# A change to a kernel

A Trainium2 kernel in raw Bass. Each change is traced through the code before it is run; then its result is given, and at the end why.

## The inputs

From the reference program:

~~~python
D_MODEL = 1024
BATCH = 1
SEQ = 256
DEPTH = 2
CONV_WIDTH = 512
CONV_GROUPS = 8
CONV_K = 3
MLA_HEADS = 8
MLA_Q_LORA = 256
MLA_KV_LORA = 128
MLA_NOPE = 64
MLA_ROPE = 32
MLA_V = 64
MLA_QK = MLA_NOPE + MLA_ROPE
ROPE_THETA = 10000.0
DIL_PATTERNS = ((128, 1), (512, 4), (2048, 16))
DIL_GROUPS = len(DIL_PATTERNS)
DIL_HEADS = 8
DIL_HEAD_DIM = 64
DIL_WIDTH = DIL_HEADS * DIL_HEAD_DIM
N_BRANCH = 3
Q_BLOCK = 128
EPS = 1e-6
SPLIT_SIZES = ((CONV_WIDTH,) * 4
               + (MLA_Q_LORA, MLA_KV_LORA, MLA_ROPE, MLA_HEADS * MLA_V)
               + (DIL_GROUPS * DIL_WIDTH,) * 3 + (DIL_WIDTH,)
               + (N_BRANCH * D_MODEL,))
SPLIT_POINTS = tuple(int(v) for v in np.cumsum(SPLIT_SIZES)[:-1])
N_IN = int(sum(SPLIT_SIZES))
DEPTH_2 = 1
CTX_LEN = 256
GRID_W = 64
HEAD_DIM = 64
GQA_HEADS = 8
GQA_KV_HEADS = 2
GQA_GROUP = GQA_HEADS // GQA_KV_HEADS
DIFF_HEADS = 4
DIFF_V_DIM = 2 * HEAD_DIM
MIX_WIDTH = GQA_HEADS * HEAD_DIM + DIFF_HEADS * DIFF_V_DIM
def setup_inputs(seed=0):
    out = dict(first_inputs(seed))
    for name, value in second_inputs(seed + 1).items():
        if name != "x":
            out[name + "_2"] = value
    return out
def setup_inputs(seed=0):
    import zlib
    import numpy as np
    out = dict(_drawn_inputs(seed))
    spreads = {}
    factors = {'conv_b': 3.55,
     'q_a_norm_g': 8.0,
     'kv_a_norm_g': 8.0,
     'mla_q_norm_g': 7.841,
     'mla_k_norm_g': 7.309,
     'dil_q_norm_g': 8.0,
     'dil_k_norm_g': 6.934,
     'g_attn_2': 4.295,
     'gqa_q_norm_2': 8.0,
     'gqa_k_norm_2': 8.0,
     'diff_subln_2': 22.935,
     'b_router_2': 42.808,
     'b_in_2': 52.11,
     'b_out_2': 64.0,
     'g_ffn_2': 7.562}
    for name, (base, spread) in spreads.items():
        noise = np.random.default_rng([zlib.crc32(name.encode()), seed]).standard_normal(out[name].shape)
        drawn = base * np.exp(spread * noise) if base else spread * noise
        out[name] = jnp.asarray(drawn.astype(out[name].dtype))
    for name, factor in factors.items():
        out[name] = (out[name] * factor).astype(out[name].dtype)
    return out
~~~

## The kernel

This version passes the check below. Parts that the changes do not touch are left out, as marked.

~~~python
from contextlib import ExitStack
import concourse.bass as bass
from concourse import mybir
F32 = mybir.dt.float32
F32R = mybir.dt.float32r
I32 = mybir.dt.int32
ALU = mybir.AluOpType
ACT = mybir.ActivationFunctionType
AX = mybir.AxisListType
P = 128
T = 256
TT = T // P
D = 1024
DC = D // P
LAYERS = 2
EPS = 1e-6
W = 512
HALF = 64
MQK, MROPE, MHEADS = 96, 32, 8
GROUPS, DHEADS = 3, 8
# ... lines 21 to 25 left out
LRING = 2
PARTS = 3
RING = 4
# ... lines 29 to 37 left out
ADA_LOAD = {2: 1, 4: 2, 6: 3, 8: 4, 10: 5, 12: 6, 13: 7}
UNITS = [("ada", None, (0,))]
# ... lines 40 to 44 left out
for n_, (kind, who) in enumerate(LONG):
# ... lines 46 to 50 left out
PREP = len(UNITS)
# ... lines 52 to 56 left out
FILL = len(UNITS)
UNITS += [("merge", 22 + b, (p, b)) for b in range(3) for p in range(4)]
MERGED = len(UNITS)
UNITS += [("out", 25 + n, (n, p)) for n in range(2) for p in range(2)]
NU = len(UNITS)
NT = 28
# ... lines 63 to 65 left out
NQ = 4 * len(SPLIT)
QUARTER = {u: 4 * i for i, (_, u) in enumerate(SPLIT)}
NQ_PREP, NQ_FILL, NQ_MERGED = QUARTER[PREP], QUARTER[FILL], QUARTER[MERGED]
assert NQ % PARTS == 0
NUSED = 3 * (NQ - NQ_MERGED + NQ_FILL) // 4
BANKS = 4
SHORT = [u for u, x in enumerate(UNITS) if x[0] in ("ada", "mq", "mkv")]
BANK = [BANKS + SHORT.index(u) % 2 if u in SHORT else (u - sum(v < u for v in SHORT)) % BANKS for u in range(NU)]
PER_BANK = (NU - len(SHORT)) // BANKS
# ... lines 75 to 86 left out
QN = 6
JOBS = [("mla", h) for h in range(MHEADS)] + [("dil", h, t) for h in range(DHEADS) for t in range(TT)]
NJ = len(JOBS)
ROUNDS = []
for job in JOBS:
# ... lines 92 to 103 left out
NM = NJ + 1
NTR = NN + NR
NS = NJ + 1
# ... lines 107 to 135 left out
PAIRS = NEXP // 2
LAYER_PARAMS = dict(norm_g=DC, b_gate=3 * DC, conv_w=12, conv_b=4, q_a=2, kv_a=1, dil_q=3, dil_k=3,
# ... lines 138 to 144 stand in the diff
    for name, n in widths.items():
        out[name] = (at, n)
        at += n
    return out, at
# ... lines 149 to 155 stand in the diff
          w_o, w_ada, w_qkv, w_o2, e_in, eb_in, e_out, eb_out, out, sizes=None, debug=None):
    PER = sizes or CHAINED
    with ExitStack() as ctx:
        def sb(name, shape, dt=F32):
            return ctx.enter_context(nc.sbuf_tensor(name, shape, dt))
        def sem(name):
            return ctx.enter_context(nc.semaphore(name))
        with ExitStack() as before_block:
# ... lines 164 to 166 left out
            w_hi = early("w_hi", [P, PARTS, 2, W], F32R)
            w_lo = early("w_lo", [P, PARTS, 2, W], F32R)
            h_lo = early("h_lo", [P, DC, T], F32R)
# ... lines 170 to 188 stand in the diff
        w_uq_sb = upper[:, 4 * W:4 * W + 2 * 768].rearrange("p (c n) -> p c n", c=2)
        w_ukv_sb = upper[:, 4 * W + 2 * 768:4 * W + 2 * 768 + D]
# ... lines 191 to 194 left out
        top = [0]
        def take(*shape):
            n = 1
            for s in shape:
                n *= s
            v = space[:, top[0]:top[0] + n]
            top[0] += n
            if len(shape) == 2:
                return v.rearrange("p (a b) -> p a b", b=shape[1])
            if len(shape) == 3:
                return v.rearrange("p (a b c) -> p a b c", b=shape[1], c=shape[2])
            return v
        ssum = take(8)
        var = take(8)
# ... lines 209 to 218 stand in the diff
        dqT = take(12, T)
        dkT = take(12, T)
        dv = take(TT, 3 * W)
        assert top[0] == LATENT_AT
# ... lines 223 to 228 left out
        y_hi = [latent_r[:, 0:4, :], latent_r[:, 8:12, :], h_hi[:, 4:8, :]]
        y_lo = [latent_r[:, 4:8, :], latent_r[:, 12:16, :], h_lo[:, 4:8, :]]
        qn = [turned[:, 0, :], turned[:, 1, :], conv.rearrange("p c t -> p (c t)")[:, W:2 * W],
              yC.rearrange("p c t -> p (c t)")[:, 0:W], yC.rearrange("p c t -> p (c t)")[:, W:2 * W],
              yB.rearrange("p c t -> p (c t)")[:, W:2 * W]]
        assert len(qn) == QN
# ... lines 235 to 241 stand in the diff
        brsx = take(T)
        ctx_x = take(DC, T)
        assert top[0] <= phase0 + TT * MROPE + 24 * T
# ... lines 245 to 247 left out
        hc = take(DC, T)
# ... lines 249 to 256 left out
        mix = ctx_x
        gs = take(2, DC)
# ... lines 259 to 265 stand in the diff
        xs = take(DC, P)
        onehot = take(2, SLOTS)
# ... lines 268 to 292 left out
        jt2 = space[:, jt_at:jt_at + MAXJOBS * 96].rearrange("p (a b) -> p a b", b=96)
        jobe = take(MAXJOBS)
# ... lines 295 to 311 stand in the diff
        mixed = ctx.enter_context(nc.psum_tensor("mixed", [P, W], F32))
        loaded = sem("loaded")
        par_loaded = sem("par_loaded")
# ... lines 315 to 320 stand in the diff
        stream_ready = sem("stream_ready")
        stream_hi = sem("stream_hi")
# ... lines 323 to 325 left out
        squared = sem("squared")
        hready = sem("hready")
        unit_done = sem("unit_done")
        bank_free = [sem(f"bank_free{i}") for i in range(BANKS + 2)]
        scored = sem("scored")
        score_free = sem("score_free")
# ... lines 332 to 349 left out
        asked = sem("asked")
        bpar_loaded = sem("bpar_loaded")
        ctanh = sem("ctanh")
        silu_ready = sem("silu_ready")
        bsquared = sem("bsquared")
# ... lines 355 to 403 left out
        def free_of(u):
            return bank_free[BANK[u]]
        def freed(l, u):
            return l * sum(b == BANK[u] for b in BANK) + sum(b == BANK[u] for b in BANK[:u]) + 2
        def done(l, u):
            return (l + 1) * NU + u + 1
# ... lines 410 to 429 left out
        SCORE0, FLIP0, MIXED0 = LAYERS * NS, LAYERS * NTR, LAYERS * NM
# ... lines 431 to 436 left out
        def score_left(s):
            s1 = s - S_JOBS
            alone = not 1 <= s1 < 2 * AHEADS
            return SCORE0 + s + (1 if alone else 0)
        def half_of(j):
            return j % 2 if BJOBS[j][0] == "gqa" else 0
        def block_sync(sp):
# ... lines 444 to 460 left out
            def expert_tile(we, wo, j):
                if j < 4:
                    src = we.rearrange("(p j r) n -> p j (r n)", p=P, j=4)[:, j, :]
                else:
                    src = wo.rearrange("(b p a) n -> p b (a n)", p=P, b=2)[:, j - 4, :]
# ... lines 466 to 513 left out
        def block_tensor(pe):
            pe.sem_inc(mused, 4)
            def start(u):
                tl = BUNITS[u][1]
                before = LAYERS * 16 * NT // LRING if tl % RING < LRING else 0
                pe.wait_ge(landed[tl % RING], before + 16 * (tl // RING + 1))
# ... lines 520 to 531 stand in the diff
                    start(u)
                b, w8 = place(u)
                if kind == "ada":
                    ins = ada_rows(pe, b, w8, parts)
                    if 1 in parts:
                        ins.then_inc(unit_done, 1)
# ... lines 538 to 540 left out
                if kind in ("qa", "qb"):
                    src, tt = h, t
                else:
                    src, tt = (hc, t) if t < TT else (h, t - TT)
# ... lines 545 to 547 left out
                if 1 in parts:
                    ins.then_inc(unit_done, 1)
            def turn(u):
                r = BTURNED.index(u)
                pe.wait_ge(bqn_ready, r + 1)
                pe.wait_ge(flip_free, FLIP0 + BFLIPS.index(("turn", u)) + 1)
# ... lines 554 to 606 left out
            for j in range(NBJ + 1):
# ... lines 608 to 618 left out
                    bfill()
# ... lines 620 to 626 stand in the diff
                                start=True, stop=True)
            ins.then_inc(scored, 1)
# ... lines 629 to 633 left out
            for part in range(2):
                if part:
                    pe.wait_ge(mix_ready, 1)
                for u in range(BQKV, NBU):
# ... lines 638 to 645 left out
                    if part:
                        ins.then_inc(unit_done, 1)
# ... lines 648 to 654 stand in the diff
            wr = b_("w_router").rearrange("p (c e) -> p c e", c=DC)
# ... lines 656 to 676 left out
            pe.matmul(mixed[:, 64:96], ones, chosen[:, 1, :], start=False, stop=True).then_inc(mixed_done, 1)
# ... lines 678 to 783 left out
            with pe.If(n_jobs > 0):
                with pe.Fori(0, n_jobs) as i:
# ... lines 786 to 795 left out
                    pe.wait_ge(eout_free, i + NEXP + 2)
# ... lines 797 to 809 stand in the diff
            def stream_root(n, s):
                act.wait_ge(bvar, n)
                act.activation(brsx, bvarx, ACT.Sqrt).then_inc(broot, 1)
            stream_root(1, 0)
            stream_root(2, 1)
            def evacuate_block(u):
                kind, _, who = BUNITS[u]
                b = bank[u % BANKS]
                if kind in ("qa", "ka"):
                    n = BNORMED.index(u)
                    act.wait_ge(unit_done, bdone(u))
# ... lines 821 to 823 left out
                    act.activation(bsquare[:, 0:w], b[:, 0:w], ACT.Square).then_inc(bsquares, 1)
                    act.wait_ge(bvaru, n + 1)
                    act.activation(rs, var, ACT.Sqrt).then_inc(brootu, 1)
                elif kind == "vb":
                    act.wait_ge(unit_done, bdone(u))
                    act.activation(vb[:, who[0], :], b[:, :], ACT.Copy).then_inc(bank_free[u % BANKS], 1)
                elif kind == "ada":
                    act.wait_ge(unit_done, bdone(u))
                    act.activation(bmodrow[:, who[0], :], b[:, :], ACT.Copy).then_inc(bank_free[u % BANKS], 1)
            def unturn(u):
# ... lines 834 to 838 left out
                dst = dict(qa=qaT, ka=kaT, qb=qbT, kb=kbT)[kind][:, 0:n, t * P:(t + 1) * P]
# ... lines 840 to 887 left out
            def gathered(n, q):
                act.wait_ge(gathered_half, n)
                src = (flip[:, :], score[:, W:2 * W])[q]
# ... lines 891 to 925 left out
        def block_vector(dve, link, steps, base):
# ... lines 927 to 985 left out
            def evacuate_block(u):
# ... lines 987 to 996 left out
                if kind in ("qa", "ka"):
# ... lines 998 to 1005 left out
                    dst = q if kind == "qa" else kdup.rearrange("p a b -> p (a b)")[:, 0:P]
# ... lines 1007 to 1014 left out
                else:
                    dst = q
# ... lines 1017 to 1130 left out
            iota = c_("iota")
# ... lines 1132 to 1143 left out
            src, s = cand0, 1
            k = 0
            while s < 96:
                dst = cand[:, k % 2, :]
                dve.tensor_copy(dst[:, 0:s], src[:, 0:s])
                link(dve.tensor_tensor(dst[:, s:96], src[:, s:96], src[:, 0:96 - s], ALU.add))
                src, s, k = dst, 2 * s, k + 1
# ... lines 1151 to 1153 left out
            link(dve.tensor_tensor(jt, to(jshape, cand0), to(jshape, c_("job"), 2), ALU.is_equal))
# ... lines 1155 to 1163 left out
            def gates_of(hh, e, where):
                for t in range(TT):
                    quarters = selg[:, t, :].rearrange("p (a s) -> p a s", s=SLOTS)
                    dst = quarters[:, 0::3, :] if hh == 0 else quarters[:, 1:3, :]
# ... lines 1168 to 1228 left out
            dve.wait_ge(scored, SCORE0 + S_FINAL + 1)
            dve.tensor_scalar(bvarx, score[:, 0:T], 1.0 / D, EPS, ALU.mult, ALU.add).then_inc(bvar, 1)
# ... lines 1231 to 1237 left out
                    ins.then_inc(final_ready, 1)
        def columns(weights, a, n):
# ... lines 1240 to 1247 stand in the diff
                    m -= LRING
                layer = l - 1 if n < LRING else l
                split = [u for tl, u in SPLIT if tl == m]
                if split:
                    sp.wait_ge(lo_done, split_count(layer, QUARTER[split[0]] + 3))
                else:
                    sp.wait_ge(unit_done, done(layer, max(u for u, x_ in enumerate(UNITS) if x_[1] == m)))
                sp.sem_inc(asked, 1)
            def tile(l, n, dst, src):
                slot_free(l, n)
                sp.dma_start(dst, src).then_inc(landed[n % LRING], 16)
            def slot(n):
                return ring[:, n % LRING, :].rearrange("p (c n) -> p c n", c=DC)
            for l in range(LAYERS):
# ... lines 1262 to 1291 stand in the diff
                for b in range(BANKS):
                    sp.wait_ge(bank_free[b], LAYERS * PER_BANK + 1)
                sp.dma_start(out, x[:]).then_inc(stored, 16)
                sp.wait_ge(stored, 16)
            else:
# ... lines 1297 to 1304 stand in the diff
                pe.wait_ge(free_of(u), freed(l, u) - 1)
            def unit(l, u):
                kind, tl, who = UNITS[u]
                bank_left(l, u)
                b = bank_of(u)
                if kind == "ada":
                    pe.wait_ge(ada_landed, l * (32 * ADAS) + 16 * (who[0] + 1))
                    ins = ada_rows(pe, b[:, 0:T], ada_sb, (0, 1))
                elif kind == "mq":
                    half, t = who
                    pe.wait_ge(uq_loaded, l * 32 + 32)
# ... lines 1316 to 1318 left out
                elif kind == "mkv":
                    half, t = who
                    ins = pe.matmul(b[:, :], cT[:, 2, t * P:(t + 1) * P], w_ukv_sb[:, half * W:(half + 1) * W],
                                    start=True, stop=True)
                else:
                    p, br = who
                    k = QUARTER[u - p] + p
                    pe.wait_ge(lo_done, split_count(l, k))
                    pe.wait_ge(y_ready, l * 3 + (2, 2, 3)[br])
# ... lines 1328 to 1335 left out
                ins.then_inc(unit_done, 1)
            def quarter(l, u, q):
                kind = UNITS[u][0]
                k = QUARTER[u] + q
                if q == 0:
# ... lines 1341 to 1348 stand in the diff
                    if kind in ("lora", "dq", "dk", "dv"):
                        t = slice(who * P, (who + 1) * P)
                        for i in range(2):
                            c = 2 * q + i
                            for x_, w_ in ((h_hi, w_hi), (h_hi, w_lo), (h_lo, w_hi)):
                                ins = pe.matmul(b[:, 0:n], x_[:, c, t], w_[:, k % PARTS, i, 0:n],
# ... lines 1355 to 1366 left out
                    if q == 3:
                        ins.then_inc(unit_done, 1)
                if q < 3:
                    ins.then_inc(quarter_used, 1)
            def turn(l, u):
# ... lines 1372 to 1375 left out
                src = qn[n % QN]
# ... lines 1377 to 1389 left out
            def scores(l, j):
                pe.wait_ge(score_free, l * NS + j + 2)
                job = JOBS[j]
# ... lines 1393 to 1405 left out
            def values(l, j):
                job = JOBS[j]
# ... lines 1408 to 1412 left out
                for r, cols in enumerate(ROUNDS[j]):
# ... lines 1414 to 1421 left out
                    for i, c in enumerate(cols):
# ... lines 1423 to 1426 left out
                        else:
                            t = job[2]
                            g, kt = c // (t + 1), c % (t + 1)
                            o = mixed[lo:lo + HALF, 0:P]
                            v = dv[:, kt, g * W + hd * HALF:g * W + (hd + 1) * HALF]
# ... lines 1432 to 1445 stand in the diff
                            quarter(l, u, q)
                            if (u, q) in TURN:
                                turn(l, TURN[u, q])
                    elif u - 1 not in QUARTER:
                        if UNITS[u][0] == "mq" and UNITS[u][2] == (0, 0):
# ... lines 1451 to 1454 left out
                for j in range(NJ + 1):
# ... lines 1456 to 1461 left out
                    if j == 0:
                        for b in (BANKS, BANKS + 1):
                            last = max(u for u in range(PREP) if BANK[u] == b)
                            pe.wait_ge(free_of(last), freed(l, last))
# ... lines 1466 to 1469 left out
                for u in range(FILL, MERGED):
                    unit(l, u)
# ... lines 1472 to 1482 stand in the diff
            def squares_of(l, n, src, width):
                act.wait_ge(squares_used, l * NN + n + 1)
                act.activation(square[:, 0:width], src, ACT.Square).then_inc(squares, 1)
            def root(l, n):
                act.wait_ge(var_ready, l * NN + n + 1)
                act.activation(rs, var, ACT.Sqrt).then_inc(rs_ready, 1)
            def unflip(l, n):
# ... lines 1490 to 1498 left out
                elif kind in ("dq", "dk"):
                    g = who[0]
                    dst = (dqT if kind == "dq" else dkT)[:, 4 * g:4 * g + 4, cols]
                    ins = act.activation(dst, v[:, 0:4, :], ACT.Copy,
                                         scale=l_("dil_q" if kind == "dq" else "dil_k", g, 1))
                else:
                    half = who[0]
                    dst = (mqT if kind == "mq" else mkT)[0:MQK, 4 * half:4 * half + 4, cols]
# ... lines 1507 to 1509 left out
            def evacuate(l, u):
# ... lines 1511 to 1514 left out
                if kind == "ada":
                    act.wait_ge(unit_done, done(l, u))
                    half = slice(T * (who[0] % 2), T * (who[0] % 2) + T)
# ... lines 1518 to 1548 left out
            def exp(l, j):
                job = JOBS[j]
# ... lines 1551 to 1567 left out
            def split_to(l, k_end):
                while split[0] < k_end:
                    k = split[0]
                    split[0] += 1
                    m, layer = (k - PARTS, l) if k >= PARTS else (k - PARTS + NQ, l - 1)
                    if NQ_FILL <= m < NQ_MERGED:
                        act.wait_ge(unit_done, done(layer, SPLIT[m // 4][1] + m % 4))
                    elif m % 4 == 3:
                        act.wait_ge(unit_done, done(layer, SPLIT[m // 4][1] + 1))
                    else:
                        act.wait_ge(quarter_used, used_count(layer, m))
                    tl = SPLIT[k // 4][0]
                    q = k % 4
                    if q == 0:
                        act.wait_ge(landed[tl % LRING], l * (16 * NT // LRING) + 16 * (tl // LRING + 1))
                    act.activation(split_part(w_hi, k), raw_part(k), ACT.Copy).then_inc(hi_done, 1)
            def round_branch(l, br):
                if br == 0:
                    act.wait_ge(conv_ready, l + 1)
                elif br == 1:
                    act.wait_ge(scored, l * NS + MHEADS + 1)
                    act.wait_ge(mixed_free, l * NM + MHEADS + 2)
                else:
                    act.wait_ge(unit_done, done(l, FILL - 1))
# ... lines 1592 to 1613 stand in the diff
                        k = QUARTER[u]
                        for q in range(4):
                            split_to(l, k + q + 1 + PARTS)
                            if (u, q) in TURN:
                                unflip(l, NORMED.index(TURN[u, q]))
# ... lines 1619 to 1623 left out
                for j in range(NJ + 1):
# ... lines 1625 to 1628 left out
                    for r in range(len(ROUNDS[j - 1]) if j else 0):
                        if r:
                            unflip_probs(l, j - 1, r)
                        split_to(l, NQ_PREP + sum(QUARTERS[:j]) + r + 1 + PARTS)
                    for u in DONE_IN[j]:
                        evacuate(l, u)
                    split_to(l, NQ_PREP + sum(QUARTERS[:j + 1]) + PARTS)
                    if j in (10, 12):
# ... lines 1637 to 1646 stand in the diff
        def _(pool):
            pool.sem_inc(lo_done, NQ)
            for l in range(LAYERS):
# ... lines 1650 to 1654 left out
        def _(dve):
            steps = [0]
            base = [0]
            def link(ins):
# ... lines 1659 to 1665 stand in the diff
            link(dve.memset(var, 1.0))
            link(dve.memset(silu[:], 0.0))
            dve.wait_ge(ctanh, 1)
# ... lines 1669 to 1674 stand in the diff
                return dve.tensor_scalar(dst, src, 1.0 / n, EPS, ALU.mult, ALU.add)
            def heads(v, n):
                return v.rearrange("p (a b) -> p a b", b=n)
            def rotate(v, cos, sin, n):
# ... lines 1679 to 1684 left out
                dve.tensor_tensor(r1[:, :, 0, :], v[:, :, 1, :], sin[:, :, 0, :].broadcast_to(part), ALU.mult)
# ... lines 1686 to 1694 stand in the diff
                dve.tensor_tensor(y_lo[br], (conv, yB, yC)[br], y_hi[br], ALU.subtract).then_inc(y_ready, 1)
            def normalize(l, u):
                kind, _, who = UNITS[u]
                n = NORMED.index(u)
# ... lines 1699 to 1701 left out
                if kind == "mkv":
                    half = who[0]
                    dve.wait_ge(unit_done, done(l, u))
# ... lines 1705 to 1707 left out
                    dve.tensor_copy(mch[:, :, HALF:MQK], kpe[:, t:t + 1, :].broadcast_to([P, 4, MROPE])).then_inc(copied, 1)
                    dve.tensor_copy(heads(mv[:, t, half * 256:(half + 1) * 256], HALF),
                                    kv[:, :, HALF:P]).then_inc(free_of(u), 1)
# ... lines 1711 to 1739 left out
                else:
                    src = heads(b[:, 0:384], MQK) if kind == "mq" else mc[:, :, :]
# ... lines 1742 to 1751 left out
            def evacuate(l, u):
# ... lines 1753 to 1761 left out
                pair = slice(2 * p, 2 * p + 2)
# ... lines 1763 to 1775 left out
                elif kind == "ab":
# ... lines 1777 to 1784 left out
                    dve.tensor_tensor(conv[:, pair, :], conv[:, pair, :], both, ALU.mult).then_inc(free, 1)
                elif kind == "az":
                    dve.wait_ge(free_of(u - 2), freed(l, u - 2))
                    dve.scalar_tensor_tensor(out=heads(mtmp, T), in0=heads(tanh_z, T), scalar=1.0,
                                             in1=both, op0=ALU.add, op1=ALU.mult).then_inc(free, 1)
                    dve.wait_ge(free, freed(l, u))
# ... lines 1791 to 1796 left out
                elif kind == "merge":
                    br = who[1]
                    gsl = gates[:, DC * br + 2 * p:DC * br + 2 * p + 2, :]
                    total = heads((score[:, 0:W], score[:, W:2 * W], flip[:, :], mixed[:, :])[p], T)
                    dst = total if br == 0 else heads(mtmp, T)
                    dve.scalar_tensor_tensor(out=dst, in0=gsl, scalar=1.0, in1=both, op0=ALU.add,
                                             op1=ALU.mult).then_inc(free, 1)
                    dve.wait_ge(free, freed(l, u))
# ... lines 1805 to 1814 stand in the diff
                                             op0=ALU.mult, op1=ALU.add).then_inc(free, 1)
            def mask(l, j):
                job = JOBS[j]
                dve.wait_ge(scored, l * NS + j + 2)
                pr, st = probs[:, j % 2, :], stat[:, j % 2, :]
                if job[0] == "mla":
                    dve.tensor_tensor(pr[:, 0:384], score[:, 0:384], c_("mask"), ALU.add).then_inc(score_free, 1)
                    dve.wait_ge(score_free, l * NS + j + 3)
# ... lines 1823 to 1825 left out
                else:
# ... lines 1827 to 1834 left out
                    ins.then_inc(score_free, 1)
                    dve.wait_ge(score_free, l * NS + j + 3)
                    link(dve.tensor_reduce(st[:, 0:1], pr[:, 0:3 * n], AX.X, ALU.max))
                    dve.tensor_scalar(st[:, 2:3], st[:, 0:1], -1.0, None, ALU.mult).then_inc(masked, 1)
            def divide(l, j):
                job = JOBS[j]
# ... lines 1841 to 1851 left out
            def gated(l, j):
                job = JOBS[j]
# ... lines 1854 to 1857 left out
                cols = slice(0, T) if job[0] == "mla" else slice(job[2] * P, (job[2] + 1) * P)
                n = T if job[0] == "mla" else P
                dst = y[lo:lo + HALF, hd // 2, cols]
                dve.scalar_tensor_tensor(out=dst, in0=mixed[lo:lo + HALF, 0:n], scalar=0.5, in1=dst,
                                         op0=ALU.mult, op1=ALU.mult).then_inc(mixed_free, 1)
# ... lines 1863 to 1883 stand in the diff
                    if j < NJ:
                        mask(l, j)
# ... lines 1886 to 1900 left out
                dve.wait_ge(free_of(FILL - 1), freed(l, FILL - 1))
                dve.wait_ge(free_of(FILL - 2), freed(l, FILL - 2))
# ... lines 1903 to 1905 left out
            if debug != "layers":
                steps[0] += start + (LAYERS - 1) * PER["layer"]
                base[0] = 0
                block_vector(dve, link, steps, base)
def constants():
    import numpy as np
# ... lines 1912 to 1918 stand in the diff
    out["cosm"] = np.stack([np.cos(ang), np.cos(ang)], axis=2)
    out["sinm"] = np.stack([-np.sin(ang), np.sin(ang)], axis=2)
    query = np.concatenate([np.broadcast_to(p[:, None], (P, P)), np.broadcast_to(p[:, None] + P, (P, T))], axis=1)
    key = np.concatenate([np.arange(P), np.arange(T)])[None, :]
# ... lines 1923 to 1938 left out
def arrange(inputs):
# ... lines 1940 to 1959 left out
    layer_params = np.concatenate([lay[k].reshape(P, LAYERS, -1) for k in LAYER_PARAMS], axis=2)
# ... lines 1961 to 1994 left out
~~~

## The check

Each version is built for the chip and then run in the instruction-level simulator with its race detector on. The run must end, and the outputs must be finite and agree with the reference within bounds. A version can fail by a data race, a semaphore race, a deadlock, NaN or inf, wrong values, a read of memory that it has not written, or a refusal by the build. The simulator fills memory that was never written with NaN and refuses most reads of bytes that still belong to an earlier tile. The race detector takes semaphore waits and drains, with what follows from them, as order. Queue order serves between TensorE's matmuls and transposes, except in the row-tile case below; on another engine it does not order a compute instruction's write after an earlier compute instruction's read, whatever the distance. It also counts as data races, when nothing orders them, two engines on one PSUM bank and 32-partition quadrant, reads included; two matmuls from different row tiles of one tiling mode into one bank and quadrant; and two Pool instructions in which different Q7 cores both read or both write the same 16 partitions, the cores being counted from each operand's start partition. A wait on an engine's compute instruction covers its earlier compute instructions. Most reads of SBUF or PSUM bytes last written under another tensor's name are refused, padding included.

## Change 1, to the kernel above

~~~diff
--- before.py
+++ after.py
@@ -138,7 +138,7 @@
                     mla_q=MQK, mla_k=MQK)
 BLOCK_PARAMS = dict(b_ada=48, g_attn=DC, g_ffn=DC, g_final=DC, subln=1, gqa_q=HALF,
                     gqa_k=HALF, lam=4 * HALF, b_router=NEXP, w_router=DC * NEXP)
-CONSTS = dict(ident=P, ones=P, cosm=2 * 32, sinm=2 * 32, mask=384, dist=GROUPS * 384, iota=2 * P,
+CONSTS = dict(ident=P, cosm=2 * 32, sinm=2 * 32, mask=384, dist=GROUPS * 384, iota=2 * P,
               cosx=2 * 64, sinx=2 * 64, before=P, pick=2, expert=3 * NEXP, start=3 * NEXP, job=MAXJOBS)
 def places(widths):
     at, out = 0, {}
@@ -149,7 +149,7 @@
 LP, NLP = places(LAYER_PARAMS)
 BP, NBP = places(BLOCK_PARAMS)
 CP, NCP = places(CONSTS)
-CHAINED = dict(layer=177, pair=2, job=2)
+CHAINED = dict(layer=176, pair=2, job=2)
 def slope(g, h):
     return 2.0 ** (-8.0 * (g * DHEADS + h + 1) / (GROUPS * DHEADS))
 def build(nc, c_in, xT, ctxT, consts, layer_params, block_params, w_in, w_uq, w_ukv, w_out_a, w_out_b, w_out_c,
@@ -170,19 +170,21 @@
         assert 2 * PARTS * 2 * W + DC * T <= (RING - LRING) * TILE
         ring = sb("ring", [P, MRING, TILE])
         cst = sb("cst", [P, NCP])
+        ones = sb("ones", [P, P])[:]
         cvec = sb("cvec", [P, DC, 2])
         silu = sb("silu", [P, DC, 32])
         mod = sb("mod", [P, 48, 2])
-        par = sb("par", [P, NLP])
+        par = sb("par", [P, LAYERS * NLP])
+        layer_now = [0]
         x = sb("x", [P, DC, T])
         with nc.sbuf_tensor("h_hi", [P, DC, T], F32R) as h_hi:
             pass
         h = sb("h", [P, DC, T])
-        LATENT_AT = 3 * 8 + 2 * 8 + 4 * MQK + 2 * 1024 + 2 * W + TT * MROPE + 24 * T + TT * 3 * W
+        LATENT_AT = 3 * 8 + 2 * 8 + 2 * 1024 + 2 * W + TT * MROPE + 24 * T + TT * 3 * W
         with ExitStack() as before_space:
             before_space.enter_context(nc.sbuf_tensor("before_latent", [P, LATENT_AT], F32))
             latent_r = before_space.enter_context(nc.sbuf_tensor("latent_r", [P, 2 * MHEADS, T], F32R))
-        space = sb("space", [P, 20980])
+        space = sb("space", [P, 20880])
         upper = ring[:, RING:MRING, :].rearrange("p s n -> p (s n)")
         gates = upper[:, 0:3 * DC * T].rearrange("p (c t) -> p c t", t=T)
         modrow = upper[:, 0:4 * W].rearrange("p (a n) -> p a n", n=W)
@@ -209,10 +211,10 @@
         rs = take(8)
         varx, rsx = square[:, 0:T], square[:, T:2 * T]
         stat = take(2, 8)
-        mc = take(4, MQK)
         probs = take(2, 1024)
         turned = take(2, W)
         rope = probs[:, 0, :].rearrange("p (a n) -> p a n", a=2)
+        mc = probs[:, 0, P:P + 4 * MQK].rearrange("p (a n) -> p a n", a=4)
         cT = probs[:, 1, 0:3 * T].rearrange("p (a n) -> p a n", a=3)
         phase0 = top[0]
         kpe = take(TT, MROPE)
@@ -235,7 +237,7 @@
         mtmp = square
         squares_x = merged_x = dv.rearrange("p a b -> p (a b)")[:, 0:DC * T].rearrange("p (c t) -> p c t", t=T)
         normed_x = dkT[:, 0:DC, :]
-        assert top[0] <= 20980, top[0]
+        assert top[0] <= 20880, top[0]
         top[0] = phase0
         bpar = take(NBP)
         bvarx = take(T)
@@ -259,7 +261,7 @@
         kdup = take(2, 2 * HALF)
         lamt = take(2, HALF)
         lam = take(8)
-        assert top[0] <= 20980, top[0]
+        assert top[0] <= 20880, top[0]
         top[0] = phase0 + NBP + 2 * T
         hTM = take(TT, D)
         bin_sb = take(2 * D)
@@ -295,17 +297,18 @@
         jobs_ = take(MAXJOBS)
         posb = take(TT, 1)
         jobi = take(MAXJOBS + 1).bitcast(I32)
-        assert top[0] <= 20980, top[0]
+        assert top[0] <= 20880, top[0]
         def c_(name):
             a, n = CP[name]
             return cst[:, a:a + n]
         def l_(name, i=0, n=None):
             a, m = LP[name]
+            a += layer_now[0] * NLP
             return par[:, a + i:a + i + (n or m)]
         def b_(name, i=0, n=None):
             a, m = BP[name]
             return bpar[:, a + i:a + i + (n or m)]
-        ident, ones = c_("ident"), c_("ones")
+        ident = c_("ident")
         bank = [ctx.enter_context(nc.psum_tensor(f"bank{i}", [P, W], F32)) for i in range(BANKS)]
         score = ctx.enter_context(nc.psum_tensor("score", [P, 2 * W], F32))
         flip = ctx.enter_context(nc.psum_tensor("flip", [P, W], F32))
@@ -315,6 +318,9 @@
         uq_loaded = sem("uq_loaded")
         ada_landed = sem("ada_landed")
         par_ready = sem("par_ready")
+        c_loaded = sem("c_loaded")
+        x_loaded = sem("x_loaded")
+        ones_ready = sem("ones_ready")
         hi_done = sem("hi_done")
         lo_done = sem("lo_done")
         quarter_used = sem("quarter_used")
@@ -520,12 +526,11 @@
                 pe.wait_ge(bank_free[u % BANKS], bfreed(u) - 1)
             def place(u):
                 return bank[u % BANKS], ring[:, BUNITS[u][1] % RING, :].rearrange("p (c n) -> p c n", c=DC)
-            for s, src in ((0, h[:]), (1, hc)):
-                pe.wait_ge(bsquared, s + 1)
-                pe.wait_ge(score_free, score_left(s))
-                for c in range(DC):
-                    ins = pe.matmul(score[:, 0:T], ones, src[:, c, :], start=c == 0, stop=c == DC - 1)
-                ins.then_inc(scored, 1)
+            pe.wait_ge(bsquared, 1)
+            pe.wait_ge(score_free, score_left(1))
+            for c in range(DC):
+                ins = pe.matmul(score[:, 0:T], ones, hc[:, c, :], start=c == 0, stop=c == DC - 1)
+            ins.then_inc(scored, 1)
             def project(u, parts=(0, 1)):
                 kind, _, who = BUNITS[u]
                 if 0 in parts:
@@ -620,7 +625,7 @@
                 for u in BDONE_IN[j - 1] if j else ():
                     if u in BTURNED:
                         turn(u)
-            pe.wait_ge(bsquared, 3)
+            pe.wait_ge(bsquared, 2)
             pe.wait_ge(score_free, score_left(S_SUB))
             for i in range(2):
                 ins = pe.matmul(score[:, i * W:(i + 1) * W], ones, hc[:, 2 * i:2 * i + 2, :].rearrange("p a t -> p (a t)"),
@@ -648,7 +653,7 @@
             pe.wait_ge(score_free, score_left(S_FFN))
             for c in range(DC):
                 if c % 2 == 0:
-                    pe.wait_ge(bsquared, 4 + c // 2)
+                    pe.wait_ge(bsquared, 3 + c // 2)
                 ins = pe.matmul(score[:, 0:T], ones, h[:, c, :], start=c == 0, stop=c == DC - 1)
             ins.then_inc(scored, 1)
             pe.wait_ge(mixed_free, MIXED0 + M_LOGITS + 1)
@@ -797,13 +802,12 @@
                     scatter(range(DC)).then_inc(scattered, 1)
             for c in range(DC):
                 if c % 2 == 0:
-                    pe.wait_ge(bsquared, 8 + c // 2)
+                    pe.wait_ge(bsquared, 7 + c // 2)
                 ins = pe.matmul(score[:, 0:T], ones, h[:, c, :], start=c == 0, stop=c == DC - 1)
             ins.then_inc(scored, 1)
         def block_scalar(act):
-            act.wait_ge(free_of(NU - 1), freed(LAYERS - 1, NU - 1))
-            act.activation(h[:], x[:], ACT.Square).then_inc(bsquared, 1)
             act.wait_ge(bpar_loaded, 32)
+            act.wait_ge(scored, SCORE0 + 1)
             act.activation(hc, ctx_x, ACT.Square).then_inc(bsquared, 1)
             act.wait_ge(lam_in, 1)
             act.activation(lam[:, 2:4], lam[:, 0:2], ACT.Exp).then_inc(lam_exp, 1)
@@ -1240,8 +1244,10 @@
             return weights[:, a:a + n].rearrange("(c p) n -> p c n", p=P)
         @block.sync
         def _(sp):
-            for dst, src in ((cst[:], consts), (cvec[:].rearrange("p c b -> p (c b)"), c_in), (x[:], xT)):
-                sp.dma_start(dst, src).then_inc(loaded, 16)
+            sp.dma_start(cvec[:].rearrange("p c b -> p (c b)"), c_in).then_inc(c_loaded, 16)
+            for half in range(2):
+                sp.dma_start(x[:, 4 * half:4 * half + 4, :], xT[:, 4 * half:4 * half + 4, :]).then_inc(x_loaded, 16)
+            sp.dma_start(par[:, :], layer_params.rearrange("p a n -> p (a n)")).then_inc(par_loaded, 16)
             def slot_free(l, n):
                 m = (n - LRING) % NT
                 if m == NT - 1:
@@ -1262,30 +1268,36 @@
                 wl = w_in[bass.ds(l, 1)].rearrange("a k n -> (a k) n")
                 starts = [COL_LORA] + [a + g * W for a in (COL_DQ, COL_DK, COL_DV) for g in range(GROUPS)]
                 starts += [COL_BZ, COL_CZ, COL_AC, COL_AX, COL_AB, COL_AZ] + [COL_GATE + i * W for i in range(6)]
-                def ada_half(n):
-                    before = done(l, UNITS.index(("ada", None, (n - 1,)))) if n else done(l - 1, NU - 1)
-                    sp.wait_ge(unit_done, before)
+                def ada_half(n, l):
+                    if n:
+                        sp.wait_ge(unit_done, done(l, UNITS.index(("ada", None, (n - 1,)))))
+                    elif l:
+                        sp.wait_ge(free_of(MERGED - 1), freed(l - 1, MERGED - 1))
                     sp.sem_inc(asked, 1)
                     sp.dma_start(ada_sb, w_ada[:, bass.ds(l * 4 * W + n * T, T)].rearrange("(c p) n -> p c n", p=P)
                                  ).then_inc(ada_landed, 16)
+                def latent_weights(l):
+                    sp.dma_start(w_uq_sb, w_uq[bass.ds(l, 1)].rearrange("a (c p) n -> p (a c) n", p=P)).then_inc(uq_loaded, 16)
+                    sp.dma_start(w_ukv_sb, w_ukv[bass.ds(l, 1)].rearrange("a p n -> p (a n)")).then_inc(uq_loaded, 16)
                 for n, a in enumerate(starts):
                     if n in ADA_LOAD:
-                        ada_half(ADA_LOAD[n])
+                        ada_half(ADA_LOAD[n], l)
                     width = W if n else LORA
                     tile(l, n, slot(n)[:, :, 0:width], columns(wl, a, width))
-                    if n == 1:
-                        sp.wait_ge(unit_done, done(l - 1, NU - 1))
-                        sp.sem_inc(asked, 1)
-                        sp.dma_start(par[:, :], layer_params[:, bass.ds(l, 1), :].rearrange("p a n -> p (a n)")).then_inc(par_loaded, 16)
-                        ada_half(0)
-                        sp.dma_start(w_uq_sb, w_uq[bass.ds(l, 1)].rearrange("a (c p) n -> p (a c) n", p=P)).then_inc(uq_loaded, 16)
-                        sp.dma_start(w_ukv_sb, w_ukv[bass.ds(l, 1)].rearrange("a p n -> p (a n)")).then_inc(uq_loaded, 16)
+                    if n == 0 and l == 0:
+                        ada_half(0, 0)
+                    if n == 1 and l == 0:
+                        sp.dma_start(cst[:], consts).then_inc(loaded, 16)
+                        latent_weights(0)
                 for b, wb in enumerate((w_out_a, w_out_b, w_out_c)):
                     tile(l, 22 + b, ring[:, (22 + b) % LRING, :].rearrange("p (c n) -> p c n", c=4),
                          wb[bass.ds(l, 1)].rearrange("a (c p) n -> p (a c) n", p=P))
                 wol = w_o[bass.ds(l, 1)].rearrange("a k n -> (a k) n")
                 for n in range(2):
                     tile(l, 25 + n, slot(25 + n), columns(wol, n * W, W))
+                if l + 1 < LAYERS:
+                    ada_half(0, l + 1)
+                    latent_weights(l + 1)
                 slot_free(l, NT - 1)
                 sp.sem_inc(landed[(NT - 1) % LRING], 16)
             if debug == "layers":
@@ -1297,8 +1309,6 @@
                 block_sync(sp)
         @block.tensor
         def _(pe):
-            pe.wait_ge(loaded, 48)
-            pe.wait_ge(silu_ready, 1)
             pe.sem_inc(unit_done, NU)
             pe.sem_inc(quarter_used, NUSED)
             def bank_left(l, u):
@@ -1341,8 +1351,8 @@
                     bank_left(l, u)
                     bank_left(l, u + 1)
                 pe.wait_ge(lo_done, split_count(l, k))
-                if kind in ("lora", "out") and q % 2 == 0:
-                    pe.wait_ge(hready, l * 4 + (0 if kind == "lora" else 2) + q // 2 + 1)
+                if kind in ("lora", "out"):
+                    pe.wait_ge(hready, l * 8 + (0 if kind == "lora" else 4) + q + 1)
                 n = LORA if kind == "lora" else W
                 for who in range(2):
                     b = bank_of(u + who)
@@ -1432,14 +1442,24 @@
                             first, last = c == 0, c == blocks - 1
                         ins = pe.matmul(o, v, pt[:, i * P:(i + 1) * P], start=first, stop=last)
                 ins.then_inc(mixed_done, 1)
+            def sums(l, pieces):
+                for i in pieces:
+                    if i == 0:
+                        pe.wait_ge(score_free, l * NS + 1)
+                    pe.wait_ge(squared, l * 4 + i + 1)
+                    for c in (2 * i, 2 * i + 1):
+                        ins = pe.matmul(score[:, 0:T], ones, squares_x[:, c, :], start=c == 0, stop=c == DC - 1)
+                    if i == 3:
+                        ins.then_inc(scored, 1)
+            pe.wait_ge(ones_ready, 1)
+            sums(0, range(2))
             for l in range(LAYERS):
-                pe.wait_ge(score_free, l * NS + 1)
-                for c in range(DC):
-                    if c % 4 == 0:
-                        pe.wait_ge(squared, l * 2 + c // 4 + 1)
-                    ins = pe.matmul(score[:, 0:T], ones, squares_x[:, c, :], start=c == 0, stop=c == DC - 1)
-                ins.then_inc(scored, 1)
+                sums(l, range(2, 4))
+                if l == 0:
+                    pe.wait_ge(silu_ready, 1)
                 unit(l, 0)
+                if l == 0:
+                    pe.wait_ge(loaded, 16)
                 for u in range(HEAD, PREP):
                     if u in QUARTER:
                         for q in range(4):
@@ -1472,11 +1492,14 @@
                 for u in range(MERGED, NU, 2):
                     for q in range(4):
                         quarter(l, u, q)
+                        if u == NU - 2 and q == 1:
+                            sums(l + 1, range(2))
+            sums(LAYERS, range(2, 4))
             if debug != "layers":
                 block_tensor(pe)
         @block.scalar
         def _(act):
-            act.wait_ge(loaded, 48)
+            act.wait_ge(c_loaded, 16)
             act.sem_inc(flip_free, 1)
             act.activation(tanh_z[:, 0:2 * DC], cvec[:].rearrange("p c b -> p (c b)"), ACT.Tanh,
                            scale=0.5).then_inc(ctanh, 1)
@@ -1592,22 +1615,32 @@
                     act.wait_ge(mixed_free, l * NM + NM + 1)
                 act.activation(y_hi[br], (conv, yB, yC)[br], ACT.Copy).then_inc(y_rounded, 1)
             def stream_high(l, n, src):
-                half = slice(4 * (n % 2), 4 * (n % 2) + 4)
-                act.wait_ge(stream_ready, l * 4 + n + 1)
-                act.activation(h_hi[:, half, :], src[:, half, :], ACT.Copy).then_inc(stream_hi, 1)
+                piece = slice(2 * (n % 4), 2 * (n % 4) + 2)
+                act.wait_ge(stream_ready, l * 8 + n + 1)
+                if n == 6:
+                    act.wait_ge(unit_done, done(l, MERGED - 1))
+                act.activation(h_hi[:, piece, :], src[:, piece, :], ACT.Copy).then_inc(stream_hi, 1)
+            def squares_of_x(l, i):
+                if l:
+                    u = NU - 4 + i
+                    act.wait_ge(free_of(u), freed(l - 1, u))
+                else:
+                    act.wait_ge(x_loaded, 16 * (i // 2) + 16)
+                piece = slice(2 * i, 2 * i + 2)
+                act.activation(squares_x[:, piece, :], x[:, piece, :], ACT.Square).then_inc(squared, 1)
+            for i in range(4):
+                squares_of_x(0, i)
+            act.wait_ge(ones_ready, 1)
+            act.activation(stat[:, 0, 7:8], ones[:, 0:1], ACT.Sqrt)
+            act.wait_ge(par_ready, 1)
             for l in range(LAYERS):
-                for i in range(2):
-                    u = NU - 3 + 2 * i
-                    act.wait_ge(free_of(u), freed(l, u) - PER_BANK)
-                    act.activation(squares_x[:, 4 * i:4 * i + 4, :], x[:, 4 * i:4 * i + 4, :],
-                                   ACT.Square).then_inc(squared, 1)
+                layer_now[0] = l
                 split[0] = 0
-                split_to(l, PARTS)
                 act.wait_ge(score_free, l * NS + 2)
                 act.activation(rsx, varx, ACT.Sqrt).then_inc(rsx_ready, 1)
-                act.wait_ge(par_ready, l + 1)
-                stream_high(l, 0, normed_x)
-                stream_high(l, 1, normed_x)
+                for n in range(4):
+                    split_to(l, min(n + 1, PARTS))
+                    stream_high(l, n, normed_x)
                 evacuate(l, 0)
                 for u in range(HEAD, PREP):
                     if u in QUARTER:
@@ -1637,10 +1670,16 @@
                         round_branch(l, 1 if j == 10 else 0)
                 round_branch(l, 2)
                 split_to(l, NQ_MERGED + 1)
-                stream_high(l, 2, merged_x)
+                stream_high(l, 4, merged_x)
+                split_to(l, NQ_MERGED + 2)
+                stream_high(l, 5, merged_x)
                 split_to(l, NQ_MERGED + PARTS)
-                stream_high(l, 3, merged_x)
+                stream_high(l, 6, merged_x)
+                stream_high(l, 7, merged_x)
+                act.activation(stat[:, 0, 7:8], ones[:, 0:1], ACT.Sqrt)
                 split_to(l, NQ)
+                for i in range(4):
+                    squares_of_x(l + 1, i)
             if debug != "layers":
                 block_scalar(act)
         @block.gpsimd
@@ -1659,7 +1698,7 @@
                 steps[0] += 1
                 ins.then_inc(chain, 1)
                 dve.wait_ge(chain, base[0] + steps[0])
-            dve.wait_ge(loaded, 48)
+            dve.memset(ones, 1.0).then_inc(ones_ready, 1)
             for s in (score_free, mixed_free, squares_used, *bank_free):
                 dve.sem_inc(s, 1)
             link(dve.memset(up[:, :, 0:2], 0.0))
@@ -1669,6 +1708,12 @@
             link(dve.scalar_tensor_tensor(out=silu[:, :, 0:2], in0=tanh_z[:, 0:2 * DC].rearrange("p (c b) -> p c b", b=2),
                                           scalar=1.0, in1=cvec[:], op0=ALU.add, op1=ALU.mult))
             dve.tensor_scalar(silu[:, :, 0:2], silu[:, :, 0:2], 0.5, None, ALU.mult).then_inc(silu_ready, 1)
+            dve.wait_ge(par_loaded, 16)
+            for l in range(LAYERS):
+                layer_now[0] = l
+                dve.tensor_scalar(l_("dil_q"), l_("dil_q"), HALF ** -0.5, None, ALU.mult)
+                link(dve.tensor_scalar(l_("b_gate"), l_("b_gate"), 0.5, None, ALU.mult))
+            dve.sem_inc(par_ready, 1)
             start = steps[0]
             steps[0] = 0
             def mean(dst, src, n):
@@ -1686,9 +1731,9 @@
                 link(dve.tensor_tensor(r1[:, :, 1, :], v[:, :, 0, :], sin[:, :, 1, :].broadcast_to(part), ALU.mult))
                 return dve.tensor_tensor(v, r0, r1, ALU.add)
             def stream_low(l, n, src):
-                half = slice(4 * (n % 2), 4 * (n % 2) + 4)
-                dve.wait_ge(stream_hi, l * 4 + n + 1)
-                dve.tensor_tensor(h_lo[:, half, :], src[:, half, :], h_hi[:, half, :],
+                piece = slice(2 * (n % 4), 2 * (n % 4) + 2)
+                dve.wait_ge(stream_hi, l * 8 + n + 1)
+                dve.tensor_tensor(h_lo[:, piece, :], src[:, piece, :], h_hi[:, piece, :],
                                   ALU.subtract).then_inc(hready, 1)
             def low_branch(l, n, br):
                 dve.wait_ge(y_rounded, l * 3 + n + 1)
@@ -1805,10 +1850,12 @@
                     if br:
                         link(dve.tensor_tensor(total if br == 1 else merged_x[:, pair, :], total, heads(mtmp, T),
                                                ALU.add))
-                    if br == 2 and p % 2 == 1:
+                    if br == 2:
                         dve.sem_inc(stream_ready, 1)
-                    if u >= MERGED - 2:
-                        stream_low(l, 2 if u == MERGED - 2 else 3, merged_x)
+                        if p:
+                            stream_low(l, 3 + p, merged_x)
+                        if p == 3:
+                            stream_low(l, 7, merged_x)
                 elif kind == "out":
                     c = 4 * who[0] + 2 * p
                     dve.scalar_tensor_tensor(out=x[:, c:c + 2, :], in0=both, scalar=0.5, in1=x[:, c:c + 2, :],
@@ -1863,21 +1910,21 @@
             for l in range(LAYERS):
                 base[0] = l * PER["layer"] + start
                 steps[0] = 0
-                dve.wait_ge(par_loaded, l * 16 + 16)
-                link(dve.tensor_scalar(l_("dil_q"), l_("dil_q"), HALF ** -0.5, None, ALU.mult))
-                dve.tensor_scalar(l_("b_gate"), l_("b_gate"), 0.5, None, ALU.mult).then_inc(par_ready, 1)
-                dve.wait_ge(par_ready, l + 1)
+                layer_now[0] = l
                 dve.wait_ge(scored, l * NS + 1)
                 dve.tensor_scalar(varx, score[:, 0:T], 1.0 / D, EPS, ALU.mult, ALU.add).then_inc(score_free, 1)
                 dve.wait_ge(rsx_ready, l + 1)
                 link(dve.reciprocal(rsx, rsx))
-                for c in range(DC):
-                    ins = dve.scalar_tensor_tensor(out=normed_x[:, c, :], in0=x[:, c, :], scalar=l_("norm_g", c, 1),
-                                                   in1=rsx, op0=ALU.mult, op1=ALU.mult)
-                    if c % 4 == 3:
-                        ins.then_inc(stream_ready, 1)
-                stream_low(l, 0, normed_x)
-                stream_low(l, 1, normed_x)
+                for n in range(4):
+                    for c in (2 * n, 2 * n + 1):
+                        ins = dve.scalar_tensor_tensor(out=normed_x[:, c, :], in0=x[:, c, :], scalar=l_("norm_g", c, 1),
+                                                       in1=rsx, op0=ALU.mult, op1=ALU.mult)
+                    ins.then_inc(stream_ready, 1)
+                    if n:
+                        stream_low(l, n - 1, normed_x)
+                stream_low(l, 3, normed_x)
+                if l == 0:
+                    dve.wait_ge(loaded, 16)
                 for u in range(PREP):
                     evacuate(l, u)
                 for j in range(NJ + 1):
@@ -1912,7 +1959,6 @@
     out = {}
     p = np.arange(P)
     out["ident"] = np.eye(P)
-    out["ones"] = np.ones((P, P))
     tok = np.arange(T, dtype=np.float32).reshape(TT, P).T
     inv = 10000.0 ** (-np.arange(0, MROPE, 2, dtype=np.float32) / MROPE)
     ang = tok[:, :, None] * inv.astype(np.float32)
~~~

### Trace

1. The hunks in order:
 - `ones` leaves `CONSTS` and becomes its own SBUF tensor.
 - `CHAINED` layer count goes 177 to 176.
 - `par` holds both layers, indexed by `layer_now`; `space` shrinks from 20980 to 20880.
 - `mc` moves onto `probs[:, 0, 128:512]`; `LATENT_AT` drops 384.
 - New semaphores: `c_loaded`, `x_loaded`, `ones_ready`.
 - The block loses its first stream sum, and `bsquared` thresholds drop by one.
 - SP order: cvec, two halves of x on `x_loaded`, `par`, then weights; next-layer ada and latent weights load at layer end.
 - `hready` and `stream_ready` count 8 per layer; `squared` counts 4.
 - PE gets `sums`; ACT gets `squares_of_x` and two dummy Sqrt writes to `stat[:, 0, 7:8]`.
 - DVE memsets `ones`, scales `par` for both layers up front, and streams h in four pieces.

2. Space. Removing `mc` lowers everything placed after it by 384 elements. A total that fitted 20980 is then at most 20596, below 20880, where it is placed relative to `top`. In SBUF, `ones` cancels its loss from `cst`, `space` returns 400 bytes, and `par` adds `NLP * 4` bytes. The printed fields (8+24+12+4+2+1+3+3+96+96) give 249, about 996 bytes. Net growth is about 600 bytes. `MRING` and `MAXJOBS` are on left-out lines, so the total cannot be formed.

3. Chain count. Does 176 match? Each layer loses one `link`, on `dil_q`; the `b_gate` instruction was not a link. The two new links come before `start = steps[0]`, so they enter `start`. 177 - 1 = 176. Closed.

4. `mc` on `probs`. `rope` splits `probs[:, 0, :]` into halves at 0 and 512. Rotating four heads of 32 takes 128 elements in each half: 0..127 and 512..639. `mc` is 128..511, so they do not overlap. `cT` is in `probs[:, 1]`. Job 0's mask writes `probs[0]` after the prep units, and DVE waits through the normalisation chain before it. The exact slices in `rotate` are left out; the sizes fit.

5. Pieces of h. For layer 0, normed pieces give `stream_ready` 1..4, and merge p=0..3 of branch 2 gives 5..8. `stream_high(l, 4)` waits for 5. DVE at p=1 runs `stream_low(l, 4)`, at p=2 piece 5, at p=3 pieces 6 and 7. `hready` reaches 8, and "out" waits for `4 + q + 1`. Piece 6 overwrites `h_hi[:, 4:6]`, which is `y_hi[2]`. Could a merge matmul still read it? ACT first waits `done(l, MERGED - 1)`, which closes that, and `h_lo` follows through `stream_hi`. Deadlock: ACT's split for `NQ_MERGED + 1` needs merge p=2, whose bank was freed in branch 1, so PE advances.

6. `sums(l + 1, range(2))` after quarter 1 of the last pair. It needs the squares of units NU-4 and NU-3, while ACT first runs `split_to(l, NQ)`. The last k is NQ-1, with m = NQ-4, quarter 0 of that pair; its `quarter_used` increment precedes the sums. No cycle. `score` also holds merge totals, but `squared` follows the freeing of an "out" unit, after the merges on DVE. `squares_x` overwrites `merged_x` only after `stream_low(l, 7)`.

7. Next-layer loads. `ada_half(0, l + 1)` waits `free_of(MERGED - 1)`, after the last gate read, so `upper` may be overwritten. `latent_weights` follows it in SP order. `uq_loaded` is waited for at its full 32 per layer. `ada_landed` loads are separated by unit completions. Closed.

8. Block counts. `scored` reaches SCORE0+1 from `sums(LAYERS, ...)`. `bsquared` is 1 for `hc`, 2 for the subnorm, 3..6 for FFN, 7 onward for final. All match. `squares_x` lies at the start of `dv`; whether an early block write lands there is on left-out lines.

9. Startup. `ones` is memset by DVE under its own name, and PE and ACT wait `ones_ready`. `cvec` is covered by `c_loaded`, and on DVE through `ctanh`. `ident` and the other constants are covered by the later `loaded` 16 on PE and DVE. `par` is one DMA, with `par_loaded` 16 and then `par_ready`. Other uses of `stat` column 7 are partly left out.

10. `x_loaded`. The loop `for half in range(2)` issues two DMAs back to back on SP, both `.then_inc(x_loaded, 16)`, with no wait between them. ACT does `act.wait_ge(x_loaded, 16 * (i // 2) + 16)`: i=0 and 1 wait for 16, i=2 and 3 for 32. Does 16 mean the first half landed? The Trainium skill's DMA page says a DMA increments as up to 16 engines finish independently, completion is not FIFO per issuing engine, and two DMAs in flight sharing one semaphore let a wait pass on the other's increments. So 16 can be reached by a mixture of both halves, while bytes of `x[:, 0:4, :]` are missing. The Square at i=0 reads `x[:, 0:2, :]` right then.

11. Does anything else order it? Before those reads ACT waits only `c_loaded`, a different DMA, besides this semaphore. `ones_ready` comes later and says nothing of x. The 32 wait is sound, but it follows the reads for i=0 and 1. By contrast, the two latent loads are awaited at their full 32, and `landed` has one semaphore per ring slot, with `slot_free` before reuse. The intermediate wait on two concurrent transfers is new here.

12. Weighing. The chain, stream, block and bank counts agree. The `x_loaded` 16 wait is met at the very start, and its ambiguity is present on every schedule: increments of either DMA can satisfy it. That is a semaphore race first, and a data race on x as its consequence. Left open are the SBUF total and left-out uses of aliased regions. The remaining doubt is whether the detector takes two DMAs of one queue as completing in order; the Trainium skill says the hardware does not. The forecast is a semaphore race on `x_loaded`.

Verdict before the run: it fails with a semaphore race (chance of passing: 30 in 100).

### Result

The version failed with a semaphore race.

~~~text
SemaphoreRace: Activation (I-7622) waits for semaphore $106 x_loaded >= 16, which can be met by SP (I-53) (incremented it to 16) and also by SP (I-54) (incremented it to 32): on hardware the wait may pass after either.
~~~

## Trying a fix

Step 10 found this fault. `x_loaded` ($106) takes 16 from SP I-53 and 16 from I-54, the two halves of x, unordered with each other, so Activation I-7622's wait for 16, at i=0, is ambiguous. Each half needs its own semaphore; waiting for 32 would give up the early start.

~~~diff
--- before.py
+++ after.py
@@ -320,5 +320,5 @@
         par_ready = sem("par_ready")
         c_loaded = sem("c_loaded")
-        x_loaded = sem("x_loaded")
+        x_loaded = [sem(f"x_loaded{i}") for i in range(2)]
         ones_ready = sem("ones_ready")
         hi_done = sem("hi_done")
@@ -1247,5 +1247,5 @@
             sp.dma_start(cvec[:].rearrange("p c b -> p (c b)"), c_in).then_inc(c_loaded, 16)
             for half in range(2):
-                sp.dma_start(x[:, 4 * half:4 * half + 4, :], xT[:, 4 * half:4 * half + 4, :]).then_inc(x_loaded, 16)
+                sp.dma_start(x[:, 4 * half:4 * half + 4, :], xT[:, 4 * half:4 * half + 4, :]).then_inc(x_loaded[half], 16)
             sp.dma_start(par[:, :], layer_params.rearrange("p a n -> p (a n)")).then_inc(par_loaded, 16)
             def slot_free(l, n):
@@ -1626,5 +1626,5 @@
                     act.wait_ge(free_of(u), freed(l - 1, u))
                 else:
-                    act.wait_ge(x_loaded, 16 * (i // 2) + 16)
+                    act.wait_ge(x_loaded[i // 2], 16)
                 piece = slice(2 * i, 2 * i + 2)
                 act.activation(squares_x[:, piece, :], x[:, piece, :], ACT.Square).then_inc(squared, 1)
~~~

Each semaphore now receives one increment of 16, so a wait for 16 can only mean that its own half has landed; pieces 0 and 1 read half 0, pieces 2 and 3 read half 1. DVE reads x only after `scored`, which follows all four squares. One more semaphore is used. No tile or chain count moves. The main risk is a second fault that the first one hid, in aliased regions on left-out lines. Chance of passing: 73 in 100.

The patched version passed the check.

The run confirms that two semaphores clear the message and that nothing behind it fails the check; the patched version was not run on a chip. The patch cures the fault: each wait for 16 now names one DMA. It adds no order beyond that, keeps both halves in flight together and keeps the early squares. It costs one more semaphore. The printed code shows no other place to mend.

## Why change 1 failed

The deciding rule is on the Trainium skill's DMA page: a DMA's engines finish independently, so with two DMAs in flight on one semaphore, a wait below their joint total can pass before either has fully landed. Before the change, three DMAs shared `loaded`, but every printed wait asked for the full 48.

A chip could be harmed: Square could read unlanded bytes of `x[:, 0:4, :]`, giving a wrong sum of squares. The skill page reports stale reads from this pattern; this kernel's case is not run.

The trace in hindsight. The forecast was right, by the true cause. Step 10 decided it, and step 11 found no other order before the early reads.

Step 5 is false in one point. It says the split for `NQ_MERGED + 1` "needs merge p=2". The last k is `NQ_MERGED`, m is `NQ_MERGED - 3`, and m % 4 is 1, so it waits for p=1; the absence of a deadlock stands.

The result settles the doubt about queue order in step 12: the checker does not order the two DMAs. Step 12's data race on `x` was not reported, and the patched version has not got it. The patched version's pass also settles, for the simulator, the left-out accesses of steps 4, 8 and 9.

To carry over. When one load is split into several DMAs, check each wait below the semaphore's full total: with the DMAs in flight together on that semaphore, an intermediate value does not say which one landed.
